# A change to a kernel

A Trainium2 kernel in raw Bass. Each change is traced through the code before it is run; then its result is given, and at the end why.

## The inputs

From the reference program:

~~~python
D_MODEL = 2048
BATCH = 1
SEQ = 256
DEPTH = 1
ALPHA = (2.0 * DEPTH) ** 0.25
BETA = (8.0 * DEPTH) ** -0.25
LN_EPS = 1e-5
RMS_EPS = 1e-5
SSD_D_INNER = 2 * D_MODEL
SSD_HEAD_DIM = 64
SSD_N_HEADS = SSD_D_INNER // SSD_HEAD_DIM
SSD_N_GROUPS = 8
SSD_HEADS_PER_GROUP = SSD_N_HEADS // SSD_N_GROUPS
SSD_D_STATE = 128
SSD_CONV_W = 4
SSD_CONV_DIM = SSD_D_INNER + 2 * SSD_N_GROUPS * SSD_D_STATE
SSD_CHUNK = 128
GLA_N_HEADS = 4
GLA_D_KEY = D_MODEL // 2
GLA_D_VALUE = D_MODEL
GLA_HEAD_K = GLA_D_KEY // GLA_N_HEADS
GLA_HEAD_V = GLA_D_VALUE // GLA_N_HEADS
GLA_GATE_RANK = 16
GLA_GATE_NORMALIZER = 16.0
GLA_CHUNK = 64
D_FF = 4 * D_MODEL
IN_SPLIT_SIZES = (SSD_D_INNER, SSD_CONV_DIM, SSD_N_HEADS, GLA_D_KEY, GLA_D_KEY, GLA_D_VALUE, GLA_D_VALUE, GLA_GATE_RANK, D_MODEL, D_MODEL)
D_IN_PROJ = SSD_D_INNER + SSD_CONV_DIM + SSD_N_HEADS + 2 * GLA_D_KEY + 2 * GLA_D_VALUE + GLA_GATE_RANK + 2 * D_MODEL
_first_inputs = first_inputs
DEPTH_2 = 2
GRID_W = 64
def setup_inputs(seed=0):
    out = dict(first_inputs(seed))
    for name, value in second_inputs(seed + 1).items():
        if name != "x":
            out[name + "_2"] = value
    return out
def setup_inputs(seed=0):
    import zlib
    import numpy as np
    out = dict(_drawn_inputs(seed))
    spreads = {}
    factors = {'norm_pre_2': 4.485,
     'norm_post_2': 6.879,
     'a_q_norm_2': 8.0,
     'a_k_norm_2': 8.0,
     'b_q_norm_2': 8.0,
     'b_kv_norm_2': 8.0,
     'c_rpb_2': 8.0}
    for name, (base, spread) in spreads.items():
        noise = np.random.default_rng([zlib.crc32(name.encode()), seed]).standard_normal(out[name].shape)
        drawn = base * np.exp(spread * noise) if base else spread * noise
        out[name] = __import__('jax').numpy.asarray(drawn.astype(out[name].dtype))
    for name, factor in factors.items():
        out[name] = (out[name] * factor).astype(out[name].dtype)
    return out
~~~

## The kernel

This version passes the check below. Parts that the changes do not touch are left out, as marked.

~~~python
from contextlib import ExitStack
import numpy as np
import concourse.bass as bass
import concourse.mybir as mybir
F32 = mybir.dt.float32
F32R = mybir.dt.float32r
ALU = mybir.AluOpType
ACT = mybir.ActivationFunctionType
AX = mybir.AxisListType.X
P = 128
S = 256
NT = S // P
D = 2048
KT = D // P
# ... lines 15 to 22 stand in the diff
SSD_FIRST, SSD_PACE = 54, 26
GLA_PACE = 26
LOWER_FIRST = 8
SSD_IN = 2 * D
SSD_G, SSD_HG, SSD_P, SSD_N = 8, 8, 64, 128
SSD_H = SSD_G * SSD_HG
SQUARE = 32
CONV_W = 4
CONV_T = 2
TAP_RING = 2
WARM, FILL = 10, 3
FINE = 4
GLA_H, GLA_K, GLA_V, GLA_C, GLA_R = 4, 256, 512, 64, 16
FF = 4 * D
ALPHA = 2.0 ** 0.25
COL_Z = 0
COL_XBC = SSD_IN
COL_BC = COL_XBC + SSD_IN
COL_DT = COL_XBC + SSD_IN + 2 * SSD_G * SSD_N
COL_Q = COL_DT + SSD_H
COL_K = COL_Q + GLA_H * GLA_K
COL_V = COL_K + GLA_H * GLA_K
COL_G = COL_V + D
COL_GK = COL_G + D
COL_GATE = COL_GK + GLA_R
N_IN = COL_GATE + 2 * D
LAYERS = 2
HD = 128
A_H, A_KV, B_H, C_H = 8, 2, 4, 4
B_QL, B_KVL, B_ROPE = 512, 256, 64
GRID = 64
ROWS = S // GRID
WIN_R, WIN_C = 8, 16
UNIT_H = 4
UW = UNIT_H * HD
# ... lines 58 to 114 left out
class Block:
    def __init__(self, number, first, weight, x0, kts, n, kind, info, every):
# ... lines 117 to 119 left out
        self.pieces = max(1, kts // QK)
        self.per = min(QK, kts)
        self.last = first + self.pieces - 1
        self.order, self.tiles = list(range(self.pieces)), None
        self.before, self.ends, self.flush = [], False, False
        self.halved, self.own, self.turns = {}, None, {}
    def tile(self, q, k):
        n = self.order[q] * QK + k
# ... lines 128 to 186 left out
def tokens(t):
    return slice(t * P, (t + 1) * P)
# ... lines 189 to 192 left out
def weight_at(w, col, n):
    w = w.rearrange("(k p) n -> p k n", p=P)
    kts = min(QK, w.shape[1])
    return lambda q: [w[:, q * kts:(q + 1) * kts, col:col + n]]
def schedule(i):
# ... lines 198 to 224 left out
    into(COL_BC).before = [("start",)]
# ... lines 226 to 248 left out
    b.order = b.order[KT // QK:] + b.order[:KT // QK]
# ... lines 250 to 262 left out
    for f in range(FF // D):
        for j in range(NB):
            b = block(weight_at(i["w_up"][0], f * D + j * BLK, BLK), 0, KT, BLK, "hidden", f, j)
            if j < NB - 1:
                beside(b, "hidden", f, j, at=2 * KT // QK - 1)
# ... lines 268 to 276 left out
    for l in range(LAYERS):
# ... lines 278 to 298 left out
        up_q(LAT_Q, 0, HD)
        into2(C2_AG + UW)
        up_q(LAT_QR, HD, B_ROPE)
        for col in (C2_BG, C2_Q, C2_K, C2_V, C2_G):
            into2(col)
        sides.append((begin + 2 * KT // QK + DRAIN, "latents", (l,)))
        units = [("grouped", l, 0), ("grouped", l, 1), ("latent_unit", l), ("neighbour", l)]
        for n, (name, *info) in enumerate(units):
            sides.append((begin + UNIT_FIRST + n * UNIT_PACE, name, tuple(info)))
        first = A_H + B_H
        for j in range(NB):
            b = block(weight_at(i["w_out_2"][l][:first * P], j * BLK, BLK), KT, first, BLK, "sum",
                      ("heads", l), j, False, every=1)
        b.ends = True
        for j in range(NB):
            b = block(weight_at(i["w_out_2"][l][first * P:], j * BLK, BLK), KT + first, KT - first, BLK, "sum",
                      ("rest", l), j, True)
            if j == 0:
                beside(b, "post_begins", l, at=0)
        edge_of(2 + l, blocks[-2:])
    blocks[-1].ends = True
    sides.sort(key=lambda one: one[0])
    return blocks, sides
def emit(nc, ctx, values, i, out):
    tallies = []
    def tally(name, step=1):
        tallies.append(Tally(nc, ctx, name, values, step))
        return tallies[-1]
    def stage(name, engines="pe act dve"):
        made = Stage(nc, ctx, name, values, engines)
        tallies.extend(made.all)
        return made
    def sb(name, shape, dt=F32):
        return ctx.enter_context(nc.sbuf_tensor(name, shape, dt))
    def turned_scratch(name, n):
# ... lines 334 to 342 stand in the diff
    arena = sb("arena", [P, 14080])
    ident = sb("ident", [P, P])
    columns = sb("columns", [P, LAYERS, KT])
    bank = [ctx.enter_context(nc.psum_tensor(f"bank{b}", [P, BLK], F32)) for b in range(8)]
    class Room:
        def __init__(self, at=0):
            self.at = at
        def __call__(self, *shape):
            n = int(np.prod(shape))
            a = arena[:, self.at:self.at + n]
            self.at += n
            assert self.at <= arena.shape[1], self.at
            if len(shape) == 2:
                a = a.rearrange("p (a b) -> p a b", a=shape[0])
            if len(shape) == 3:
                a = a.rearrange("p (a b c) -> p a b c", a=shape[0], b=shape[1])
            return a
    before_proj = scratch("proj", [CONV_W - 1 + S, N_IN])
    dram = {
        "proj": before_proj[CONV_W - 1:, :],
        "shared": scratch("shared", [SSD_H + GLA_R, S]),
        "proj2": scratch("proj2", [S, N_IN2]),
        "latent": scratch("latent", [S, 2048]),
    }
    proj, proj2 = rows(dram["proj"]), rows(dram["proj2"])
    gated = rows(scratch("gated", [S, D]))
    heads_y = turned_scratch("heads_y", SSD_G - SSD_UPPER)
    heads_o = turned_scratch("heads_o", GLA_H)
    hidden_by_feature = [turned_scratch(f"hidden{f}", NB - 1) for f in range(FF // D)]
    by_feature = {("proj", COL_BC + j * BLK): None for j in range(2 * SSD_G * SSD_N // BLK)}
    by_feature.update({("proj", COL_Q + j * BLK): None for j in range(2 * GLA_H * GLA_K // BLK)})
    by_feature.update({("proj2", col): None for col in (C2_Q, C2_K)})
    by_feature.update({("latent", col): None for col in (LAT_Q, LAT_K)})
    by_feature = {at: turned_scratch(f"{at[0]}_{at[1]}", 1)[0] for at in by_feature}
    skew = scratch("skew", [C_H * DR, GRID, P])
# ... lines 378 to 384 stand in the diff
    drain_act = tally("drain_act")
    drain_dve = tally("drain_dve")
    stored = [tally(f"stored{n}", 16) for n in range(2)]
    branch_out = [tally(f"branch{n}_out", 16) for n in range(2)]
    load = [tally(f"load{n}", 16) for n in range(4)]
    half_in = [tally(f"half{n}_in", 16) for n in range(2)]
    gate_in = tally("gate_in", 16)
    hidden_out = [tally(f"hidden{n}_out", 16) for n in range(2)]
    hidden_in = [tally(f"hidden{n}_in", 16) for n in range(2)]
    total_in = tally("total_in", 16)
    columns_in = tally("columns_in", 16)
    bias_in = tally("bias_in", 16)
    post_in = [tally(f"post{j}_in", 16) for j in range(NB)]
    xr_in = [tally(f"xr{j}_in", 16) for j in range(NB)]
    ident_in = tally("ident_in", 16)
    first_in = [tally(f"first{p}_in", 16) for p in range(FINE)]
    second_in = [tally(f"second{p}_in", 16) for p in range(FINE)]
    zeros_out = tally("zeros_out", 16)
    taps_in = [tally(f"taps{n}_in", 16) for n in range(TAP_RING)]
    mix_in = [tally(f"mix{n}_in", 16) for n in range(2)]
    other_in = tally("other_in", 16)
    side_out = tally("side_out", 16)
    out_done = tally("out_done", 16)
    result_out = tally("result_out", 16)
    start = stage("start", "act dve")
    shared = stage("shared", "pe act dve pool")
    ssd = stage("ssd")
    turned = stage("turned")
    gla = stage("gla")
    merge = stage("merge")
    total_up = stage("total", "act dve")
    edge = stage("edge")
    tail = tally("tail")
    hidden = stage("hidden", "pe act dve")
    unit = stage("unit")
    post = stage("post", "act dve")
    def both_landed(b):
        return [sent_off(c) for n in range(2) for c in [last_store(b, n)] if c is not None]
    def sent_off(c):
        return (branch_out if c.kind == "ssd_branch" else stored)[c.half][c.number]
    def last_store(b, half):
        done = [c for c in blocks[:b.number + 1] if c.half == half and c.kind in ("dram", "shared_in", "ssd_branch")]
        return done[-1] if done else None
    def store_before(b):
        return last_store(blocks[b.number - 1], b.half) if b.number else None
    def drained_by(b):
        if b.kind == "shared_in":
            return drain_act[b.number]
        return drain_dve[b.number] if b.own is None else edge.dve["sum", b.own, b.info[1], NT - 1]
    start_of = {}
    for b in blocks:
        start_of.setdefault((b.kind, *b.info), b)
    room = Room()
    xin = room(KT, S)
# ... lines 439 to 523 left out
            self.edge = room(P)
            self.parts = ((self.cq, self.gq, B_QL, 4), (self.ckv, self.gkv, B_KVL, 2))
    class LatentUnit:
        def __init__(self):
            room = Room(work2)
            self.q, self.k = room(B_H, S), room(B_H, S)
            self.qr, self.v = room(NT, B_H * B_ROPE), room(NT, B_H * HD)
            self.cos, self.sin = room(NT, B_ROPE), room(NT, B_ROPE)
            self.qt, self.kt, self.pt = room(B_H, S), room(B_H, S), room(UNIT_H, S)
            self.qpe, self.kpe = room(B_H // 2, S), room(1, S)
            self.pairs, self.twice = room(NT, B_H // 2, P), room(NT, P)
            self.tmp = room(B_H, B_ROPE)
            self.gate = room(NT, UW)
            self.probs = [four(self.q), four(self.qt)]
    class Neighbour:
        def __init__(self):
            room = Room(work2)
            self.q, self.k, self.v, self.gate = room(C_H, S), room(C_H, S), room(NT, UW), room(NT, UW)
            self.qt, self.kt, self.pt = room(C_H, S), room(C_H, S), room(UNIT_H, S)
            self.bias, self.mask = room(NT, C_H * S), room(NT, S)
            self.probs = [four(self.q), four(self.k)]
    ga, la, lu, nu = Grouped(), Latents(), LatentUnit(), Neighbour()
    def tensor():
        pe = nc.tensor
        def turn(b, source, n=4):
            for k in range(n):
                op = pe.transpose(bank[b][:, k * P:(k + 1) * P], source[:, k * P:(k + 1) * P], ident[:, :])
            return op
        def zeros(n):
            for _ in range(n):
                pe.matmul(bank[7][:, 0:P], drained[:, 1, 0, 0:P], drained[:, 1, 0, 0:P], start=True, stop=True)
        def at_start():
            pe.wait_ge(*start.dve["zeros"])
            zeros(WARM)
            pe.wait_ge(*start.dve["lo", 0])
# ... lines 559 to 573 stand in the diff
            pe.wait_ge(*ident_in[()])
            pe.wait_ge(*drain_act[start_of["shared_in",].number])
            for t in range(NT):
                op = pe.transpose(bank[6][:, t * SSD_H:(t + 1) * SSD_H], drained[0:SSD_H, 1, 0, tokens(t)],
                                  ident[0:SSD_H, 0:SSD_H])
            pe.wait_ge(*columns_in[LAYERS - 1])
            n = LAYERS * KT
            op = pe.transpose(bank[6][:, P:P + n], drained[0:n, 1, 1, 0:P], ident[0:n, 0:n])
            op.then_inc(*shared.pe("dt"))
            yield 13
            pe.wait_ge(*shared.dve["aa"])
            pe.wait_ge(*load[0]["shared"])
            n2 = NT * SSD_H
            pe.matmul(bank[4][:, 0:n2], tri, flat(tab[:, AA:AA + 2, :]), start=True, stop=True)
            pe.wait_ge(*shared.pool["ones"])
            pe.matmul(bank[5][:, 0:n2], ones, flat(tab[:, AA:AA + 2, :]), start=True, stop=True).then_inc(
                *shared.pe("cs"))
            yield 16
            pe.wait_ge(*shared.dve["cs"])
            pe.transpose(bank[6][:, 0:P], flat(tab[:, CS:CS + 2, :]), ident[:, :]).then_inc(*shared.pe("cst"))
        def ssd_group(g):
            yield SSD_STEP["cb"]
            pe.wait_ge(*ssd.act["conv", g, 1])
            if g == 0:
                pe.wait_ge(*shared.act["cst"])
            else:
                pe.wait_ge(*ssd.dve["both", g - 1])
            for t in range(NT):
                pe.matmul(bank[4][:, tokens(t)], cv[:, 0, tokens(t)], cv[:, 1, tokens(t)], start=True, stop=True)
            pe.matmul(bank[4][:, S:S + P], cv[:, 0, 0:P], cv[:, 1, P:2 * P], start=True, stop=True).then_inc(
                *ssd.pe("cb", g))
            yield SSD_STEP["y"]
            pe.wait_ge(*ssd.dve["xw", g])
            for t in range(NT):
                for h in range(SSD_HG):
# ... lines 609 to 622 left out
        def gla_head(h):
# ... lines 624 to 630 left out
            for t in range(NT):
                op = pe.matmul(bank[4][:, t * GLA_K:(t + 1) * GLA_K], lowt[0:GLA_R + 1, tokens(t)],
# ... lines 633 to 669 left out
        def turn_chunk(n, m):
            c, t = CHUNKS[m]
            if m >= 4:
                pe.wait_ge(*(edge.act["ht", n, m - 4] if n else edge.dve["lo", n, m - 4]))
# ... lines 674 to 690 left out
        def attend(key, at, q_of, k_of, value, probs, pt, gate, rotated=None):
# ... lines 692 to 696 left out
            for t in range(NT):
                for hh in range(UNIT_H):
                    op = pe.matmul(scores(t, hh), q_of(hh)[:, tokens(t)], k_of(hh),
# ... lines 700 to 702 left out
            for t in range(NT if rotated else 0):
                qpe, kpe = rotated
                for hh in (0, 2, 1, 3):
                    half = slice(hh // 2 * B_ROPE, (hh // 2 + 1) * B_ROPE)
                    op = pe.matmul(scores(t, hh), qpe[half, hh % 2, tokens(t)], kpe[half, 0, :], start=False,
# ... lines 708 to 765 left out
        def result(b):
            if b.kind == "gla_branch":
                j = b.info[0]
                for t in range(NT):
                    if j:
                        pe.wait_ge(*merge.dve["lo", j - 1, t])
                    pe.wait_ge(*merge.dve["merged", j, t])
                    turn(6 + t, merged[:, b.half, t, :]).then_inc(*merge.pe("turned", j, t))
            if b.kind == "hidden" and b.info[1] == NB - 1:
                f, j = b.info
                for t in range(NT):
                    pe.wait_ge(*(hidden.dve["lo", f - 1, j, t] if f else edge.dve["lo", 0, 4 + t]))
                    pe.wait_ge(*drain_dve[b.number])
                    turn(4 + t, hid[:, b.half, t, :]).then_inc(*hidden.pe("turned", f, j, t))
        def factor_ready(b, q, ts):
            k = q * QK // 4
            if b.number == 0 and q:
                pe.wait_ge(*start.dve["lo", q])
            begins = b.halved.get(0, ("", 0, 0))
            if begins[0] == "begin" and q % 2 == 0:
                pe.wait_ge(*edge.dve["lo", begins[1], CHUNKS.index((k, ts[-1]))])
            if b.kind == "sum" and b.info[1] == 0 and q % 2 == 0:
                what = b.info[0]
                if what[0] == "mix":
                    pe.wait_ge(*merge.dve["lo", k, 1])
                if what[0] == "down":
                    pe.wait_ge(*hidden.dve["lo", what[1], k, 1])
                if what[0] == "heads":
                    pe.wait_ge(*unit.dve["out_lo", what[1], *(("a", 0), ("a", 1), ("b", 0))[k], 1])
                if what[0] == "rest":
                    pe.wait_ge(*unit.dve["out_lo", what[1], "c", 0, 1])
            if b.kind == "ssd_branch" and b.info[0] == 0:
                k = 2 * b.order[q]
                if k < KT and k % 4 == 0:
                    pe.wait_ge(*ssd.dve["lo", k // 4, NT - 1])
                if k >= KT and k % 4 == 0:
                    pe.wait_ge(*turned.dve["lo", 2 * (k - KT) // 4 + 1])
            if b.kind == "gla_branch" and b.info[0] == 0 and q % 2 == 0:
                pe.wait_ge(*merge.dve["o_lo", 2 * k + 1])
            if b.kind == "dram" and b.info[0] == "latent" and b.info[1] in (LAT_Q, LAT_K) and q == 0:
                pe.wait_ge(*unit.dve["latent_lo", b.info[2], 1 if b.info[1] == LAT_K else 0, 1])
        def stream():
# ... lines 808 to 814 stand in the diff
                if q == 0 and ts[0] == 0:
                    for name, *info in b.before:
                        for _ in stages[name](*info):
                            pass
                    if b.number >= 2:
                        pe.wait_ge(*drained_by(blocks[b.number - 2]))
                if b.kind == "shared_in":
                    shared_columns(b, q)
                    beside.reach(p, b.every)
                    continue
                factor_ready(b, q, ts)
                if ts[0] == 0 and p >= FINE:
                    pe.wait_ge(*split_lo[p])
                for k in range(b.per):
                    xk = b.tile(q, k)
                    for t in ts:
                        if p < FINE:
# ... lines 832 to 840 stand in the diff
                    continue
                op.then_inc(*summed(p))
                if p == 0:
                    zeros(FILL)
                if b.number and q == b.drain_at and not (blocks[b.number - 1].flush or blocks[b.number - 1].own is not None):
                    result(blocks[b.number - 1])
                beside.reach(p, b.every)
                if q == b.pieces - 1:
                    if b.ends:
                        beside.finish()
                    if b.flush:
                        result(b)
        stream()
    def scalar():
        act = nc.scalar
# ... lines 856 to 865 stand in the diff
            act.wait_ge(*load[p % 4]["x", p])
            A(x_hi[:, pair, :], xin[:, pair, :], ACT.Copy).then_inc(*start.act("hi", p))
        def high(b, x0, t, n=4):
            full = bank[b][:, 0:n * P].rearrange("p (k n) -> p k n", k=n)
            return A(x_hi[:, x0:x0 + n, tokens(t)], full, ACT.Copy)
        def all_stored(b):
            for s in both_landed(b):
                act.wait_ge(*s)
        def root_of(st, key, ap):
            act.wait_ge(*st.dve[("recip", *key)])
            A(ap, ap, ACT.Sqrt).then_inc(*st.act("root", *key))
        def log1p_exp(st, key, to, e, u):
            act.wait_ge(*st.dve[("abs", *key)])
            A(e, e, ACT.Exp, scale=-1.0).then_inc(*st.act("exp", *key))
            act.wait_ge(*st.dve[("u", *key)])
            A(to, u, ACT.Ln).then_inc(*st.act("ln", *key))
        def at_start():
            for p in range(AHEAD):
                split_input(p)
                if p >= FINE:
                    convert(p)
                    continue
                act.wait_ge(*first_in[p][()])
                A(w_hi[:, p, 0, :], raw[:, p, 0, :], ACT.Copy).then_inc(*start.act("w_hi", p))
                act.wait_ge(*second_in[p][()])
                A(w_hi[:, p, 1, :], raw[:, p, 1, :], ACT.Copy).then_inc(*split_hi(p))
            act.dma_start(ident[:, :], i["identity"]).then_inc(*ident_in())
            yield
        def ssd_shared():
            yield 2
            act.wait_ge(*start.dve["lo", KT // QK - 1])
            act.dma_start(tri, i["causal"]).then_inc(*load[0]("tri"))
            act.dma_start(dt_bias, row_of(i["ssd_dt_bias"][0], SSD_H)).then_inc(*load[0]("dt_bias"))
            act.dma_start(alog, row_of(i["ssd_A_log"][0], SSD_H)).then_inc(*load[0]("alog"))
            act.dma_start(tab[:, DD, :], row_of(i["ssd_D"][0], SSD_H)).then_inc(*load[0]("shared"))
            yield 9
            log1p_exp(shared, (), flat(tab[:, DT:DT + 2, :]), flat(t_b), flat(t_c))
            act.wait_ge(*load[0]["shared"])
            A(alog, alog, ACT.Exp).then_inc(*shared.act("a"))
# ... lines 905 to 911 left out
            A(flat(t_b), bank[6][:, 0:P], ACT.Copy).then_inc(*shared.act("cst"))
            act.wait_ge(*shared.act.now)
            act.dma_start(decays, flat(t_b)).then_inc(*side_out("decays"))
        def ssd_group(g):
# ... lines 916 to 930 left out
            def taps(w):
                slot = w % TAP_RING
                act.dma_start(tap_u[:, slot, :, :], rows(before_proj[w:w + S, :])[
                    :, :, COL_XBC + g * CH:COL_XBC + (g + 1) * CH]).then_inc(*taps_in[slot](g, w))
                act.dma_start(tap_w[:, slot, :], row_of(i["taps"][g, w], CH)).then_inc(*taps_in[slot](g, w))
# ... lines 936 to 942 left out
            for c in range(CONV_T):
                A(cv[:, c, :], ut[:, c, 0:S], ACT.Copy, scale=cw[:, c, 0:1]).then_inc(*ssd.act("first", g, c))
# ... lines 945 to 966 left out
            A(cross, bank[4][:, S:S + P], ACT.Copy).then_inc(*ssd.act("cross", g))
# ... lines 968 to 987 left out
            if g < SSD_UPPER:
                for t in range(NT):
                    act.wait_ge(*ssd.pe["out", g, t])
                    high(5 + t, KT + 4 * g, t).then_inc(*ssd.act("hi", g, t))
# ... lines 992 to 994 left out
        def turned_lower():
# ... lines 996 to 1004 left out
            for n in range(4):
                for t in range(NT):
# ... lines 1007 to 1009 left out
                    if t == 0:
                        act.wait_ge(*summed[end - KT // QK + 2 * n + 1])
                    high(7, 4 * n, t).then_inc(*turned.act("hi", m))
# ... lines 1013 to 1029 left out
        def gla_head(h):
# ... lines 1031 to 1062 left out
            A(att[0:GLA_C, 0:NT, GLA_C:P], bank[4][0:GLA_C, 0:S].rearrange("p (t n) -> p t n", t=NT)[:, :, GLA_C:P],
              ACT.Copy).then_inc(*gla.act("inner", h))
            A(att[:, NT, :], bank[4][:, 2 * P:3 * P], ACT.Copy).then_inc(*gla.act("cross", h))
# ... lines 1066 to 1079 left out
        def turn_heads_o():
# ... lines 1081 to 1086 left out
            for n in range(NB):
                for t in range(NT):
# ... lines 1089 to 1091 left out
                    act.wait_ge(*summed[begin + 2 * n + 1])
# ... lines 1093 to 1108 left out
        def sum_begins(n):
# ... lines 1110 to 1120 left out
            else:
                act.wait_ge(*edge.pe["turned", 0, 7])
                act.wait_ge(*edge.dve["y", 0, 7])
                act.wait_ge(*edge.dve["lo", 0, 7])
            for t in range(NT):
                yield
                A(total[:, t, :], total[:, t, :], ACT.Copy, scale=ALPHA).then_inc(*total_up.act("scaled", n, t))
# ... lines 1128 to 1137 left out
        def edge_stage(n):
# ... lines 1139 to 1143 left out
            def take(m):
                c, t = CHUNKS[m]
                act.wait_ge(*edge.pe["turned", n, m])
                if n == 0:
                    high(4 + m % 4, 4 * c, t).then_inc(*edge.act("hi", n, m))
                    return
                ht = hts[n - 1][:, m % HT_RING, :]
                if m >= HT_RING:
                    act.wait_ge(*edge.dve["lo", n, m - HT_RING])
                for k in range(4):
                    part = slice(k * P, (k + 1) * P)
                    op = A(ht[:, part], bank[4 + m % 4][:, part], ACT.Copy,
# ... lines 1156 to 1158 left out
                A(x_hi[:, 4 * c:4 * c + 4, tokens(t)], ht.rearrange("p (k n) -> p k n", k=4), ACT.Copy).then_inc(
                    *edge.act("hi", n, m))
# ... lines 1161 to 1234 left out
        def out_of_banks(key, to, banks, width):
            heads = to.shape[1]
            act.wait_ge(*unit.pe[key])
            for h in range(0, heads, 2):
                n = min(2, heads - h)
                A(to[0:width, h:h + n, :], bank[banks[h // 2]][0:width, 0:n * S].rearrange("p (h n) -> p h n", h=n),
                  ACT.Copy).then_inc(*unit.act(*((key[0] + "t",) if key[0] in "qk" else (key[0],)), *key[1:]))
        def attend(key, at, probs, pt, scale, of_bias, gate, gate_col, x0):
# ... lines 1243 to 1251 left out
            def take_probs(t):
                act.wait_ge(*unit.pe["turned_probs", *key, t])
                for n in range(2):
                    A(pt[:, 2 * n:2 * n + 2, :], bank[4 + n][:, :].rearrange("p (h n) -> p h n", h=2),
                      ACT.Copy).then_inc(*unit.act("pt", *key, t))
# ... lines 1257 to 1334 left out
        def hidden_turned(f, j):
# ... lines 1336 to 1341 left out
            if j == 0:
                act.wait_ge(*summed[start_of["hidden", f, 0].first - 1])
            for t in range(NT):
                act.wait_ge(*hidden.dve["turned", f, j, t])
                high(6 + t, KT + 4 * j, t).then_inc(*hidden.act("hi", f, j, t))
# ... lines 1347 to 1355 left out
        def result(b):
            before = store_before(b)
            if b.kind == "shared_in":
                act.wait_ge(*summed[b.last])
                act.wait_ge(*zeros_out[CONV_W - 2])
                A(drained[0:b.n, b.half, 0, 0:S], bank[2 * b.half][0:b.n, 0:S], ACT.Copy).then_inc(
                    *drain_act(b.number))
            if b.kind == "dram":
                act.wait_ge(*summed[b.last])
# ... lines 1365 to 1368 left out
                A(drained[:, b.half, 0, 0:b.n], bank[2 * b.half][:, 0:b.n], ACT.Copy, **scaled(b)).then_inc(
                    *drain_act(b.number))
            if b.kind == "latent_in":
                n, l = b.info
                act.wait_ge(*summed[b.last])
                x, _, w, _ = la.parts[n]
                if n:
                    A(kr[:, 0, :], bank[2 * b.half][:, w:b.n], ACT.Copy, **scaled(b))
                A(x[:, 0, :], bank[2 * b.half][:, 0:w], ACT.Copy, **scaled(b)).then_inc(*drain_act(b.number))
# ... lines 1378 to 1380 left out
            if b.kind == "gla_branch":
                j = b.info[0]
                sigmoid(m_gate, 1, j)
                for t in range(NT):
                    act.wait_ge(*merge.pe["turned", j, t])
                    if j == 0 and t == 0:
                        act.wait_ge(*summed[start_of["gla_branch", 0].first - 1])
                    high(6 + t, KT + 4 * j, t).then_inc(*merge.act("hi", j, t))
                if j + 1 < NB:
                    others(j + 1)
            if b.kind == "hidden" and b.info[1] == NB - 1:
                f, j = b.info
                for t in range(NT):
                    act.wait_ge(*hidden.pe["turned", f, j, t])
                    high(4 + t, KT + 4 * j, t).then_inc(*hidden.act("hi", f, j, t))
# ... lines 1396 to 1408 left out
                    *branch_out[b.half](b.number))
                if h + 1 < NB:
                    gate_of(s_gate, s_grow, h + 1, 0)
        def stream():
            beside = Beside(stages, sides)
            for b in blocks:
                for name, *info in b.before:
                    for _ in stages[name](*info):
                        pass
                for q in range(b.pieces):
                    p = b.first + q
                    if b.number == 0 and q + AHEAD < b.pieces:
                        split_input(q + AHEAD)
                    if p + AHEAD < len(places):
                        convert(p + AHEAD)
                    if b.kind == "sum" and b.info[0][0] == "rest" and b.info[1] == 2 + q:
                        squares_of(blocks[b.number - 2])
                    if b.number and q == b.drain_at and not (blocks[b.number - 1].flush or blocks[b.number - 1].own is not None):
                        result(blocks[b.number - 1])
                    if b.number and q == b.store_at and not (blocks[b.number - 1].flush or blocks[b.number - 1].own is not None):
                        store(blocks[b.number - 1])
                    beside.reach(p, b.every)
                if b.ends:
                    beside.finish()
                if b.flush:
                    result(b)
                    store(b)
        stream()
        act.wait_ge(*out_done.now)
        for t in branch_out + [side_out]:
            act.wait_ge(*t.now)
    def vector():
        dve = nc.vector
        TT, STT, TS = dve.tensor_tensor, dve.scalar_tensor_tensor, dve.tensor_scalar
# ... lines 1443 to 1450 stand in the diff
            TT(x_lo[:, pair, :], xin[:, pair, :], x_hi[:, pair, :].bitcast(F32), ALU.subtract).then_inc(
                *start.dve("lo", p))
        def lower(b, x0, t, n=4):
            full = bank[b][:, 0:n * P].rearrange("p (k n) -> p k n", k=n)
            return TT(x_lo[:, x0:x0 + n, tokens(t)], full, x_hi[:, x0:x0 + n, tokens(t)].bitcast(F32), ALU.subtract)
        def turn(to, source):
            return dve.transpose(to, source)
        def root_of(st, key, to, sums, n, eps):
            TS(to, sums, 1.0 / n, eps, ALU.mult, ALU.add).then_inc(*st.dve("mean", *key))
            dve.wait_ge(*st.dve.now)
            dve.reciprocal(to, to).then_inc(*st.dve("recip", *key))
        def log1p_exp(st, key, to, x, e, u):
            STT(e, x, -1.0, x, ALU.mult, ALU.max).then_inc(*st.dve("abs", *key))
            dve.wait_ge(*st.act[("exp", *key)])
            TS(u, e, 1.0, None, ALU.add).then_inc(*st.dve("u", *key))
            dve.wait_ge(*st.dve.now)
            STT(e, u, -1.0, e, ALU.add, ALU.subtract).then_inc(*st.dve("e", *key))
            dve.wait_ge(*st.dve.now)
            dve.wait_ge(*st.act[("ln", *key)])
            dve.reciprocal(u, u).then_inc(*st.dve("ru", *key))
            dve.wait_ge(*st.dve.now)
            TT(e, e, u, ALU.mult).then_inc(*st.dve("eu", *key))
            dve.wait_ge(*st.dve.now)
            TT(to, to, e, ALU.subtract).then_inc(*st.dve("log", *key))
            dve.wait_ge(*st.dve.now)
        def at_start():
            dve.memset(drained[:, 1, 0, 0:P], 0.0).then_inc(*start.dve("zeros"))
            for p in range(AHEAD):
                split_input(p)
                if p >= FINE:
                    convert(p)
                    continue
                dve.wait_ge(*start.act["w_hi", p])
                TT(w_lo[:, p, 0, :], raw[:, p, 0, :], w_hi[:, p, 0, :].bitcast(F32), ALU.subtract).then_inc(
                    *start.dve("w_lo", p))
                dve.wait_ge(*split_hi[p])
                TT(w_lo[:, p, 1, :], raw[:, p, 1, :], w_hi[:, p, 1, :].bitcast(F32), ALU.subtract).then_inc(
                    *split_lo(p))
            yield
        def ssd_shared():
# ... lines 1491 to 1509 left out
            TT(alog, bank[5][:, 0:SSD_H], tab[:, CS, :], ALU.subtract).then_inc(*shared.dve("left"))
            dve.wait_ge(*shared.act["left"])
            TT(tab[:, DW, :], tab[:, DT, :], alog, ALU.mult).then_inc(*shared.dve("dw"))
        def ssd_group(g):
# ... lines 1514 to 1532 left out
            def tap(w):
                slot = w % TAP_RING
                u, by = tap_u[:, slot, :, :], wide(tap_w[:, slot, :].unsqueeze(1), [P, NT, CH])
                dve.wait_ge(*taps_in[slot][g, w])
# ... lines 1537 to 1622 left out
            if g < SSD_UPPER:
                yield SSD_STEP["out"]
                for t in range(NT):
                    dve.wait_ge(*ssd.act["hi", g, t])
                    lower(5 + t, KT + 4 * g, t).then_inc(*ssd.dve("lo", g, t))
        def turned_lower():
            for n in range(4):
                for t in range(NT):
# ... lines 1631 to 1633 left out
                    if m:
                        dve.wait_ge(*turned.dve["lo", m - 1])
                    turn(by_tile(bank[7]), halves[n % 2][:, :, tokens(t)]).then_inc(*turned.dve("turned", m))
                    yield LOWER_FIRST + 3 * n + t
                    dve.wait_ge(*turned.act["hi", m])
                    lower(7, 4 * n, t).then_inc(*turned.dve("lo", m))
# ... lines 1640 to 1646 left out
        def gla_head(h):
# ... lines 1648 to 1655 left out
            dve.tensor_copy(flat(e1), x).then_inc(*gla.dve("raw", h))
# ... lines 1657 to 1661 left out
            STT(flat(e2), flat(e3), -1.0, flat(e2), ALU.add, ALU.subtract).then_inc(*gla.dve("rest", h))
# ... lines 1663 to 1667 left out
            TT(flat(gk), flat(gk), flat(e2), ALU.subtract).then_inc(*gla.dve("log", h))
            dve.wait_ge(*gla.dve.now)
            STT(flat(gk), x, 0.0, flat(gk), ALU.min, ALU.subtract).then_inc(*gla.dve("gk", h))
# ... lines 1671 to 1727 left out
        def turn_heads_o():
            for n in range(NB):
                for t in range(NT):
# ... lines 1731 to 1738 left out
                    turn(by_tile(bank[4 + k % 4]), o_in[:, n, :, tokens(t)]).then_inc(*merge.dve("o_turned", k))
# ... lines 1740 to 1746 left out
        def edge_stage(n):
            ends = [b for b in blocks if b.own == n]
            def taken(b, t):
                j = b.info[1]
                dve.wait_ge(*(summed[b.last] if t else tail[b.number]))
# ... lines 1752 to 1772 left out
            def chunk(m):
# ... lines 1774 to 1777 left out
                if n < 2:
                    dve.wait_ge(*load[1]["ln", n])
                    STT(some, some, mean_var[:, t, 0:1], ln_g[:, cols], ALU.subtract, ALU.mult).then_inc(
# ... lines 1781 to 1788 left out
            def low(m):
                c, t = CHUNKS[m]
                dve.wait_ge(*edge.act["hi", n, m])
                if n == 0:
                    lower(4 + m % 4, 4 * c, t).then_inc(*edge.dve("lo", n, m))
                    return
                part = x_lo[:, 4 * c:4 * c + 4, tokens(t)]
                TT(part, hts[n - 1][:, m % HT_RING, :].rearrange("p (k n) -> p k n", k=4),
                   x_hi[:, 4 * c:4 * c + 4, tokens(t)].bitcast(F32), ALU.subtract).then_inc(*edge.dve("lo", n, m))
# ... lines 1798 to 1903 left out
        def rope(x, heads, n, cos, sin, tmp, done, to=None, into=lambda a: a):
# ... lines 1905 to 2043 left out
        def hidden_turned(f, j):
# ... lines 2045 to 2047 left out
            for t in range(NT):
                if f or j:
                    dve.wait_ge(*hidden.dve["lo", *((f, j - 1) if j else (f - 1, NB - 2)), t])
                else:
                    dve.wait_ge(*edge.dve["lo", 0, 6 + t])
                turn(by_tile(bank[6 + t]), hid_in[half][:, :, tokens(t)]).then_inc(*hidden.dve("turned", f, j, t))
            yield 3
            for t in range(NT):
                dve.wait_ge(*hidden.act["hi", f, j, t])
                lower(6 + t, KT + 4 * j, t).then_inc(*hidden.dve("lo", f, j, t))
# ... lines 2058 to 2068 left out
        def result(b):
            before = store_before(b)
            dve.wait_ge(*summed[b.last])
# ... lines 2072 to 2095 left out
            if b.kind == "gla_branch":
# ... lines 2097 to 2109 left out
                for t in range(NT):
                    dve.wait_ge(*merge.act["hi", j, t])
                    lower(6 + t, KT + 4 * j, t).then_inc(*merge.dve("lo", j, t))
            if b.kind == "hidden":
# ... lines 2114 to 2124 left out
                for t in range(NT if j == NB - 1 else 0):
                    dve.wait_ge(*hidden.act["hi", f, j, t])
                    lower(4 + t, KT + 4 * j, t).then_inc(*hidden.dve("lo", f, j, t))
# ... lines 2128 to 2171 left out
    def gpsimd():
# ... lines 2173 to 2180 left out
        pool.wait_ge(*start.dve["lo", KT // QK - 1])
# ... lines 2182 to 2198 left out
            pool.wait_ge(*side_out["skew", l])
            pool.dma_start(nu.mask, rows(i["window"])).then_inc(*bias_in(l))
            for r in range(ROWS):
                half = slice((r % 2) * GRID, (r % 2 + 1) * GRID)
                for hh in range(C_H):
                    pool.dma_start(nu.bias[half, r // 2, hh * S:(hh + 1) * S].rearrange("p (a b) -> p a b", a=ROWS),
                                   bass.AP(skew.tensor, (hh * DR + ROWS - 1 - r) * GRID * P + GRID - 1,
                                           [[P - 1, GRID], [GRID * P, ROWS], [1, GRID]])).then_inc(*bias_in(l))
        def residual(l):
            pool.wait_ge(*unit.pe["turned_out", l, "c", 0, NT - 1])
            pool.wait_ge(*unit.dve["out_lo", l, "c", 0, NT - 1])
            pool.wait_ge(*out_done[l, NT - 1])
            first = start_of["sum", ("rest", l), 0, True].first
            for at, j, weights in RESIDUAL[l]:
                pool.wait_ge(*summed[first + at])
                cols = slice(j * BLK, (j + 1) * BLK)
                if weights:
                    pool.dma_start(post_g[:, cols], row_of(i["norm_post_2"][l][cols], BLK)).then_inc(*post_in[j](l))
                else:
                    pool.dma_start(xr[:, :, cols], rows(out[0])[:, :, cols]).then_inc(*xr_in[j](l))
        sent = [b for b in blocks if b.kind == "dram"]
        sends([b for b in blocks if b.kind == "shared_in" or b.kind == "dram" and b.info[0] == "proj"])
        for b in blocks:
            if b.kind == "hidden" and b.info[1] < NB - 1:
                f, j = b.info
                pool.wait_ge(*drain_dve[b.number])
                turned_store(pool.dma_start, hidden_by_feature[f][j], hid[:, b.half, :, :],
                             lambda: hidden_out[j % 2](f, j))
        for l in range(LAYERS):
            sends([b for b in sent if b.info[0] in ("proj2", "latent") and b.info[-1] == l])
            biases(l)
            residual(l)
        for t in stored:
            pool.wait_ge(*t.now)
# ... lines 2233 to 2241 stand in the diff
            col = 0
            for part in b.weight(b.order[q]):
                if p < FINE:
                    sp.dma_start(raw[:, p, 0, :], part[:, 0, :]).then_inc(*first_in[p]())
                    sp.dma_start(raw[:, p, 1, :], part[:, 1, :]).then_inc(*second_in[p]())
                    continue
                width = part.shape[-1]
                sp.dma_start(raw[:, slot, 0:b.per, col:col + width], part).then_inc(*landed[slot](p))
                col += width
        for m in RESULT:
            c, t = CHUNKS[m]
            cols = slice(c * BLK, (c + 1) * BLK)
            sp.wait_ge(*edge.dve["y", 1 + LAYERS, m])
            sp.dma_start(rows(out[0])[:, t, cols], total[:, t, cols]).then_inc(*result_out(m))
        sp.wait_ge(*result_out.now)
    sync()
    tensor()
    scalar()
    vector()
    gpsimd()
    return {t.name: t.values for t in tallies}
def constants():
    j, t = np.arange(P)[:, None], np.arange(P)[None, :]
    same = (j // GLA_C) == (t // GLA_C)
    most = np.where((j % GLA_C) <= np.arange(GLA_C)[None, :], np.finfo(np.float32).max, 0.0)
    c = {"most64": most, "least64": -most, "identity": j == t, "causal": j <= t, "causal64": ((j <= t) & same) / 16.0}
    tok = np.arange(S)
    for n, name in ((HD, "128"), (B_ROPE, "64")):
        half = n // 2
        freq = (np.float32(1.0) / (np.float32(10000.0) ** (np.arange(0, half, 2, dtype=np.float32)
                                                           / np.float32(half)))).astype(np.float32)
        parts_c, parts_s = [], []
        for pos in (tok // GRID, tok % GRID):
            ang = pos.astype(np.float32)[:, None] * freq[None, :]
            parts_c += [np.cos(ang), np.cos(ang)]
            parts_s += [-np.sin(ang), np.sin(ang)]
        c["cos" + name], c["sin" + name] = np.concatenate(parts_c, 1), np.concatenate(parts_s, 1)
# ... lines 2279 to 2298 left out
def kernel(**inputs):
# ... lines 2300 to 2303 left out
    arrays["x_t"] = feature_layout(np.asarray(inputs["x"])[0])
# ... lines 2305 to 2312 left out
~~~

## The check

Each version is built for the chip and then run in the instruction-level simulator with its race detector on. The run must end, and the outputs must be finite and agree with the reference within bounds. A version can fail by a data race, a semaphore race, a deadlock, NaN or inf, wrong values, a read of memory that it has not written, or a refusal by the build. The simulator fills memory that was never written with NaN and refuses most reads of bytes that still belong to an earlier tile.

## Change 1, to the kernel above

~~~diff
--- before.py
+++ after.py
@@ -15,8 +15,8 @@
 QK = 2
 BLK = 512
 NB = D // BLK
-RAW_RING = 4
-SPLIT_RING = 8
+HI_RING = 8
+LO_RING = 12
 AHEAD = 4
 DRAIN, STORE = 3, 5
 LEAD = 6
@@ -334,9 +334,10 @@
         return scratch(name, [n, BLK // SQUARE, SQUARE, S // SQUARE, SQUARE])
     def scratch(name, shape):
         return nc.dram_tensor(name, shape, F32, kind="Internal").ap()
-    raw = sb("raw", [P, RAW_RING, QK, BLK])
-    w_hi = sb("w_hi", [P, SPLIT_RING, QK, BLK], F32R)
-    w_lo = sb("w_lo", [P, SPLIT_RING, QK, BLK], F32R)
+    w_hi = sb("w_hi", [P, HI_RING, QK, BLK], F32R)
+    lo_at = nc.sbuf_base
+    w_lo = sb("w_lo", [P, LO_RING, QK, BLK], F32R)
+    raw = nc.alloc_sbuf_tensor_at("raw", [P, LO_RING, QK, BLK], F32, offset=lo_at)
     x_hi = sb("x_hi", [P, 2 * KT, S], F32R)
     x_lo = sb("x_lo", [P, 2 * KT, S], F32R)
     drained = sb("stage", [P, 2, NT, BLK])
@@ -378,7 +379,7 @@
     decays = scratch("decays", [NT * SSD_H, P])
     blocks, sides = schedule(i)
     places = [(b, q) for b in blocks for q in range(b.pieces)]
-    landed = [tally(f"raw{n}_landed", 16) for n in range(RAW_RING)]
+    landed = [tally(f"raw{n}_landed", 16) for n in range(LO_RING)]
     split_hi = tally("split_hi")
     split_lo = tally("split_lo")
     summed = tally("summed")
@@ -559,15 +560,15 @@
             yield
         def shared_columns(b, q):
             p = b.first + q
-            r = p % SPLIT_RING
+            hi, lo = p % HI_RING, p % LO_RING
             pe.wait_ge(*split_lo[p])
             o = bank[2 * b.half][0:b.n, 0:S]
             for k in range(b.per):
                 xk = b.tile(q, k)
                 a, z_ = q == 0 and k == 0, q == b.pieces - 1 and k == b.per - 1
-                pe.matmul(o, w_lo[:, r, k, 0:b.n], x_hi[:, xk, :], start=a, stop=False)
-                pe.matmul(o, w_hi[:, r, k, 0:b.n], x_hi[:, xk, :], start=False, stop=False)
-                op = pe.matmul(o, w_hi[:, r, k, 0:b.n], x_lo[:, xk, :], start=False, stop=z_)
+                pe.matmul(o, w_lo[:, lo, k, 0:b.n], x_hi[:, xk, :], start=a, stop=False)
+                pe.matmul(o, w_hi[:, hi, k, 0:b.n], x_hi[:, xk, :], start=False, stop=False)
+                op = pe.matmul(o, w_hi[:, hi, k, 0:b.n], x_lo[:, xk, :], start=False, stop=z_)
             op.then_inc(*summed(p))
         def ssd_shared():
             yield 5
@@ -808,7 +809,7 @@
             beside = Beside(stages, sides)
             for b, q, ts in in_turn(blocks):
                 p = b.first + q
-                r = p % SPLIT_RING
+                hi, lo = p % HI_RING, p % LO_RING
                 turned_now = b.turns.get((q, ts[0] if len(ts) == 1 else None))
                 if turned_now:
                     turn_chunk(*turned_now)
@@ -832,9 +833,9 @@
                             pe.wait_ge(*(split_lo[p] if k else start.dve["w_lo", p]))
                         a, z_ = q == 0 and k == 0, q == b.pieces - 1 and k == b.per - 1
                         o = bank[2 * b.half + t][:, 0:b.n]
-                        pe.matmul(o, x_hi[:, xk, tokens(t)], w_lo[:, r, k, 0:b.n], start=a, stop=False)
-                        pe.matmul(o, x_hi[:, xk, tokens(t)], w_hi[:, r, k, 0:b.n], start=False, stop=False)
-                        op = pe.matmul(o, x_lo[:, xk, tokens(t)], w_hi[:, r, k, 0:b.n], start=False, stop=z_)
+                        pe.matmul(o, x_hi[:, xk, tokens(t)], w_lo[:, lo, k, 0:b.n], start=a, stop=False)
+                        pe.matmul(o, x_hi[:, xk, tokens(t)], w_hi[:, hi, k, 0:b.n], start=False, stop=False)
+                        op = pe.matmul(o, x_lo[:, xk, tokens(t)], w_hi[:, hi, k, 0:b.n], start=False, stop=z_)
                 if ts[-1] == 0:
                     if q == b.pieces - 1:
                         op.then_inc(*tail(b.number))
@@ -856,10 +857,10 @@
         A = act.activation
         def convert(p):
             b, q = places[p]
-            act.wait_ge(*landed[p % RAW_RING][p])
-            if p >= SPLIT_RING:
-                act.wait_ge(*summed[p - SPLIT_RING])
-            A(w_hi[:, p % SPLIT_RING, 0:b.per, 0:b.n], raw[:, p % RAW_RING, 0:b.per, 0:b.n], ACT.Copy).then_inc(
+            act.wait_ge(*landed[p % LO_RING][p])
+            if p >= HI_RING:
+                act.wait_ge(*summed[p - HI_RING])
+            A(w_hi[:, p % HI_RING, 0:b.per, 0:b.n], raw[:, p % LO_RING, 0:b.per, 0:b.n], ACT.Copy).then_inc(
                 *split_hi(p))
         def split_input(p):
             pair = slice(p * QK, (p + 1) * QK)
@@ -1443,8 +1444,8 @@
         def convert(p):
             b, q = places[p]
             dve.wait_ge(*split_hi[p])
-            TT(w_lo[:, p % SPLIT_RING, 0:b.per, 0:b.n], raw[:, p % RAW_RING, 0:b.per, 0:b.n],
-               w_hi[:, p % SPLIT_RING, 0:b.per, 0:b.n].bitcast(F32), ALU.subtract).then_inc(*split_lo(p))
+            TT(w_lo[:, p % LO_RING, 0:b.per, 0:b.n], raw[:, p % LO_RING, 0:b.per, 0:b.n],
+               w_hi[:, p % HI_RING, 0:b.per, 0:b.n].bitcast(F32), ALU.subtract).then_inc(*split_lo(p))
         def split_input(p):
             pair = slice(p * QK, (p + 1) * QK)
             dve.wait_ge(*start.act["hi", p])
@@ -2233,9 +2234,9 @@
     def sync():
         sp = nc.sync
         for p, (b, q) in enumerate(places):
-            slot = p % RAW_RING
-            if p >= RAW_RING:
-                sp.wait_ge(*split_lo[p - RAW_RING])
+            slot = p % LO_RING
+            if p >= LO_RING:
+                sp.wait_ge(*summed[p - LO_RING])
             if b.number == 0:
                 pair = slice(q * QK, (q + 1) * QK)
                 sp.dma_start(xin[:, pair, :], i["x_t"][:, pair, :]).then_inc(*load[q % 4]("x", q))
~~~

### Trace

1. The hunks, in the diff's order.
 - Constants: `RAW_RING` 4 and `SPLIT_RING` 8 become `HI_RING` 8 and `LO_RING` 12.
 - Allocation: `w_hi` keeps 8 slots, `w_lo` has 12, and `raw` is placed at `lo_at`, on `w_lo`'s bytes.
 - `landed`: 12 tallies in place of 4.
 - `shared_columns` and `stream` on the tensor engine: `w_hi` is indexed by `hi`, `w_lo` by `lo`.
 - Scalar `convert`: `landed[p % 12]`, `summed[p - 8]`, `raw` slot `p % 12`.
 - Vector `convert`: output `w_lo[p % 12]`, input `raw[p % 12]`, the same bytes.
 - `sync`: slot `p % 12`; the wait `split_lo[p - 4]` becomes `summed[p - 12]`, beginning at p = 12.

2. Space. A slot is 2 × 512 × 4 = 4096 bytes per partition. Before: 4 + 8 + 8 = 20 slots, 81920 bytes. After: 8 + 12 = 20 slots, 81920 bytes, with `raw` sharing. The total does not grow. `lo_at = nc.sbuf_base` is read just before `w_lo` is allocated, so on the printed lines the two start together. Eight more semaphores are added; about fifty named tallies and thirteen stages of about three leave the total well below the 256 that the hardware has.

3. Does the in-place subtraction lose data? For p = 13, slot 1, `TT(w_lo[:, 1, ...], raw[:, 1, ...], w_hi[:, 5, ...])` reads and writes the same addresses in the same order at 4 bytes an element. A two-input `tensor_tensor` has no 2-port mode in the Trainium skill's VectorE page, so there is no half-split of the pattern; each element is read before its own result is written. The scalar engine's read of `raw` is finished because the vector engine waits `split_hi[p]`. The early pieces do it by k: `TT(w_lo[:, p, 0, :], raw[:, p, 0, :], ...)` after `start.act["w_hi", p]`, and k = 1 after `split_hi[p]`. Closed.

4. Does a new weight load overwrite a slot in use? For p = 12, slot 0, sync waits `summed[0]`. That increment sits on the last matmul of piece 0, which reads both `w_lo` k slices; matmuls complete in order. Piece 0's matmuls waited `start.dve["w_lo", 0]` and `split_lo[0]`, and these follow the scalar reads. For p = 20, slot 8, `summed[8]` closes it in the same manner. A half turn with `ts[-1] == 0` continues without `summed`, so the increment comes only with t = 1, after the last reader. Closed.

5. Is `w_hi` reuse intact? For p = 8, the scalar engine waits `summed[0]` and writes slot 0. The vector reads of slot 0 preceded `split_lo[0]`, which the matmuls awaited. Closed by `act.wait_ge(*summed[p - HI_RING])`.

6. Can the new wait in `sync` deadlock? Conversion of p already needs `summed[p - 8]`, a later count than `summed[p - 12]`. At p = 12 the need is `summed[0]`, at p = 100 `summed[88]`, while conversion needs `summed[92]`. The load's condition is always met first. No cycle.

7. `landed` sharing. Pieces 4 to 11 take tallies 4 to 11, one use each; pieces 12 to 15 take tallies 0 to 3 for the first time, as pieces 0 to 3 use `first_in` and `second_in`. Piece 16 returns to tally 4 after `summed[4]`, which follows the conversion that awaited `landed[4][4]`. Closed.

8. The removed wait also stood in front of the other DMA in the loop:
 `if b.number == 0: ... sp.dma_start(xin[:, pair, :], i["x_t"][:, pair, :]).then_inc(*load[q % 4]("x", q))`.
 Block 0 has KT / QK = 8 pieces, so q runs 0 to 7 over four semaphores: `load[0]` serves q = 0 (to 16) and q = 4 (to 32), `load[1]` serves 1 and 5, `load[2]` 2 and 6, `load[3]` 3 and 7. The question is what holds back q = 4 until the wait for q = 0 has been met.

9. Before the change, sync at p = 4 waited `split_lo[0]`. The vector engine increments it for p = 0 after `split_input(0)`, which waits `start.act["hi", 0]`, and that scalar instruction follows `act.wait_ge(*load[p % 4]["x", p])` with p = 0. Thus the wait on `load[0]` for 16 was over before q = 4 was issued.

10. After the change, p = 4 is below 12, so `if p >= LO_RING` is false. Sync issues, with no wait at all: x 0, two halves of weight 0, x 1, and so on to x 3, then x 4 on `load[0]`, weight 4, x 5 on `load[1]`, up to x 7 on `load[3]`. Issue order does not help: the Trainium skill's page on DMA says completion is not FIFO per issuing engine, each participating SDMA engine posting its own +1. It also warns that two DMAs in flight on one semaphore let the first wait pass early, because the later one's engine completions fill the count.

11. Concretely, `xin[:, pair, :]` is a 128-partition transfer, so 16 engines post +1 each. With 12 engines done for x 0 and 4 engines done for x 4, `load[0]` reads 16. The scalar engine passes its wait and reads `xin` pair 0 while four engines' shares may be missing. Does any other line order the two? The scalar engine's `split_input(0)` begins at start, and nothing in the printed `sync` depends on it before p = 12. The suspicion stands, four times over for `load[0]` to `load[3]`.

12. The later use of `load[0]` by `ssd_shared` (`"tri"` and after) comes behind `start.dve["lo", KT // QK - 1]`, which follows all eight x loads, so that adds nothing.

13. Weighing. The aliasing of `raw` and `w_lo`, the in-place subtraction and the reuse waits close. What remains is that the waits on `load[0..3]` for 16 can be met by increments of the second x load on the same semaphore, unordered with the wait on any schedule. It is met at the first input split. The missing shares would also be a data race on `xin`, but that race follows from the ambiguous count. The forecast is a semaphore race.

Verdict before the run: it fails with a semaphore race (chance of passing: 6 in 100).

### Result

The version failed with a semaphore race.

~~~text
SemaphoreRace: SP (I-62) increments semaphore 121:load0 from 16 to 32 and is not ordered after Activation (I-16324)'s wait for it >= 16, which can be met by SP (I-50) (incremented it to 16) and also by this update: on hardware the wait may pass after either.
~~~

## Trying a fix

Steps 8 to 11 found this fault. SP (I-62) is the load of x 4, which takes load0 from 16 to 32; SP (I-50) is x 0; Activation (I-16324) is the wait for 16 in `split_input(0)`. This repair keeps x 4 out of that count; eight tallies do so and leave the deeper load ring unheld.

~~~diff
--- before.py
+++ after.py
@@ -388,5 +388,5 @@
     stored = [tally(f"stored{n}", 16) for n in range(2)]
     branch_out = [tally(f"branch{n}_out", 16) for n in range(2)]
-    load = [tally(f"load{n}", 16) for n in range(4)]
+    load = [tally(f"load{n}", 16) for n in range(KT // QK)]
     half_in = [tally(f"half{n}_in", 16) for n in range(2)]
     gate_in = tally("gate_in", 16)
@@ -865,5 +865,5 @@
         def split_input(p):
             pair = slice(p * QK, (p + 1) * QK)
-            act.wait_ge(*load[p % 4]["x", p])
+            act.wait_ge(*load[p]["x", p])
             A(x_hi[:, pair, :], xin[:, pair, :], ACT.Copy).then_inc(*start.act("hi", p))
         def high(b, x0, t, n=4):
@@ -2240,5 +2240,5 @@
             if b.number == 0:
                 pair = slice(q * QK, (q + 1) * QK)
-                sp.dma_start(xin[:, pair, :], i["x_t"][:, pair, :]).then_inc(*load[q % 4]("x", q))
+                sp.dma_start(xin[:, pair, :], i["x_t"][:, pair, :]).then_inc(*load[q]("x", q))
             col = 0
             for part in b.weight(b.order[q]):
~~~

Each of the eight x loads now has its own semaphore, so a count of 16 can come only from that load. Later uses of `load[0]` to `load[3]` follow the input waits as before. Four more semaphores fit, and SBUF is unchanged. The risks are a left-out line that names an x load by its old index, and a fault in the shared bytes of `raw` and `w_lo`, which the first message could hide; the trace's waits argue against the latter. Chance of passing: 85 in 100.

The patched version passed the check.

The run confirms that four more tallies remove the ambiguous count; the patched version was not run on a chip. The patch cures the fault at the cost of four semaphores, and adds no wait. That later uses of `load[0]` to `load[3]` follow the input waits rests partly on left-out lines; the printed `"tri"` load does. A wait in `sync` on `start.act["hi", q - 4]` for q of 4 and up is another place to mend, not run here, and would hold back the weight loads.

## Why change 1 failed

A wait for at least a count is safe from an uncounted increment that could also meet it only when that increment is ordered after the wait, or after the increments that the wait counted. The message applies this rule. The Trainium skill's DMA page gives the hardware side, and reports stale data observed on trn2. `split_lo[p - RAW_RING]` used to supply the order. A chip is exposed too: the scalar engine could read part of `xin` before it lands. No chip run of this kernel is shown.

The trace in hindsight. Steps 8 to 11 decided it: the removed wait had also paced the x loads, and step 10 listed SP's unguarded issue order.

One count is false. Step 2 says "thirteen stages of about three"; the printed `stage(...)` calls number eleven, with 31 engine entries. The conclusion there still holds: 62 printed single tallies and 31 make 93, and the patched version's four more make 97, below 256.

The patched version keeps the shared `raw` and `w_lo` bytes and the `summed[p - LO_RING]` wait, so for the checker it bears out what steps 3 to 7 closed. Step 13 mentions a data race on `xin` as a consequence; no message reports it, and the patched version passed without one.

To carry over. When a wait is moved, weakened or removed, list everything else that it ordered, such as the other DMAs issued in the same loop. On each semaphore that they share, check that every increment which a wait does not count is still ordered after that wait, or after the increments that the wait counts.
